# A change to a kernel

A Trainium2 kernel in Tile. Each change is traced through the code before it is run; then its result is given, and at the end why.

## The inputs

From the reference program:

~~~python
D_MODEL = 1024
BATCH = 1
SEQ = 512
DEPTH = 1
PLE_DIM = 256
RET_HEADS = 4
RET_QK_DIM = 256
RET_V_DIM = 512
RET_CHUNK = 128
MLA_HEADS = 8
MLA_NOPE_DIM = 128
MLA_ROPE_DIM = 64
MLA_QK_DIM = MLA_NOPE_DIM + MLA_ROPE_DIM
MLA_V_DIM = 128
MLA_Q_LORA = 384
MLA_KV_LORA = 256
ATTN_BLOCK = 128
D_FF = 4 * D_MODEL
ROPE_BASE = 10000.0
RMS_EPS = 1e-6
RET_QK_W = RET_HEADS * RET_QK_DIM
RET_V_W = RET_HEADS * RET_V_DIM
MLA_V_W = MLA_HEADS * MLA_V_DIM
IN_SIZES = (RET_QK_W, RET_QK_W, RET_V_W, RET_V_W, MLA_Q_LORA, MLA_KV_LORA, MLA_ROPE_DIM, D_MODEL, D_MODEL)
IN_WIDTH = sum(IN_SIZES)
kernel_name = "hybrid_retention_mla_gated_block"
_drawn_inputs = setup_inputs
def setup_inputs(seed: int = 0) -> dict:
    key = jax.random.key(seed)
    ks = jax.random.split(key, 24)
    def dense(k, shape, fan_in):
        return jax.random.normal(k, shape, jnp.float32) * (fan_in ** -0.5)
    def gain(k, n):
        return 1.0 + 0.05 * jax.random.normal(k, (DEPTH, n), jnp.float32)
    x = jax.random.normal(ks[0], (BATCH, SEQ, D_MODEL), jnp.float32)
    p = jax.random.normal(ks[1], (DEPTH, BATCH, SEQ, PLE_DIM), jnp.float32)
    offset = jax.random.randint(ks[2], (BATCH, 1), 0, 1024, dtype=jnp.int32)
    positions = offset + jnp.arange(SEQ, dtype=jnp.int32)[None, :]
    return {
        "x": x,
        "p": p,
        "positions": positions,
        "norm_mix": gain(ks[3], D_MODEL),
        "w_in": dense(ks[4], (DEPTH, D_MODEL, IN_WIDTH), D_MODEL),
        "ret_norm": gain(ks[5], RET_V_W),
        "q_lat_norm": gain(ks[6], MLA_Q_LORA),
        "kv_lat_norm": gain(ks[7], MLA_KV_LORA),
        "w_uq": dense(ks[8], (DEPTH, MLA_Q_LORA, MLA_HEADS * MLA_QK_DIM), MLA_Q_LORA),
        "w_ukv": dense(ks[9], (DEPTH, MLA_KV_LORA, MLA_HEADS * (MLA_NOPE_DIM + MLA_V_DIM)), MLA_KV_LORA),
        "q_norm": gain(ks[10], MLA_QK_DIM),
        "k_norm": gain(ks[11], MLA_QK_DIM),
        "w_br": dense(ks[12], (DEPTH, RET_V_W, D_MODEL), RET_V_W),
        "w_bm": dense(ks[13], (DEPTH, MLA_V_W, D_MODEL), MLA_V_W),
        "w_o": dense(ks[14], (DEPTH, D_MODEL, D_MODEL), D_MODEL),
        "norm_mlp": gain(ks[15], D_MODEL),
        "w_up": dense(ks[16], (DEPTH, D_MODEL, D_FF), D_MODEL),
        "w_down": dense(ks[17], (DEPTH, D_FF, D_MODEL), D_FF),
        "norm_ple": gain(ks[18], D_MODEL),
        "w_ple_gate": dense(ks[19], (DEPTH, D_MODEL, D_MODEL), D_MODEL),
        "w_ple": dense(ks[20], (DEPTH, PLE_DIM, D_MODEL), PLE_DIM),
    }
def setup_inputs(seed=0):
    import zlib
    import numpy as np
    out = dict(_drawn_inputs(seed))
    spreads = {}
    factors = {'ret_norm': 14.997,
     'q_lat_norm': 8.0,
     'kv_lat_norm': 8.0,
     'q_norm': 8.0,
     'k_norm': 8.0,
     'norm_ple': 61.116,
     'norm_mlp': 3.755}
    for name, (base, spread) in spreads.items():
        noise = np.random.default_rng([zlib.crc32(name.encode()), seed]).standard_normal(out[name].shape)
        drawn = base * np.exp(spread * noise) if base else spread * noise
        out[name] = __import__('jax').numpy.asarray(drawn.astype(out[name].dtype))
    for name, factor in factors.items():
        out[name] = (out[name] * factor).astype(out[name].dtype)
    return out
~~~

## The kernel

This version passes the check below.

~~~python
from contextlib import ExitStack
import numpy as np
import concourse.bass as bass
import concourse.tile as tile
from concourse import mybir
from concourse._compat import with_exitstack
F32 = mybir.dt.float32
F32R = mybir.dt.float32r
I32 = mybir.dt.int32
AF = mybir.ActivationFunctionType
ALU = mybir.AluOpType
AX = mybir.AxisListType
P = 128
S = 512
D = 1024
RH, RQK, RV = 4, 256, 512
MH, NOPE, ROPE, VD = 8, 128, 64, 128
QL, KVL = 384, 256
QKD = NOPE + ROPE
DFF = 4096
EPS = 1e-6
O_RQ, O_RK, O_RV, O_RG, O_CQ, O_CKV, O_KR, O_GR, O_GM = 0, 1024, 2048, 4096, 6144, 6528, 6784, 6848, 7872
G_MIX, G_RET, G_QL, G_KVL, G_QN, G_QA, G_QB, G_KN, G_KR, G_MLP, G_PLE, G_N = (
    0, 8, 24, 27, 29, 30, 31, 32, 33, 34, 42, 50)
C_ID, C_MASK, C_IND, C_INVR, C_INVM, C_SGN, C_N = 0, 128, 256, 260, 261, 262, 263
NDYN, NW, NRAW, AHEAD = 63, 3, 3, 1
def _tiles(w, rows, cols):
    m = w[rows][:, cols]
    nk = m.shape[0] // P
    return m.reshape(nk, P, m.shape[1]).transpose(1, 0, 2).reshape(P, nk * m.shape[1])
def _rng(a, n):
    return np.arange(a, a + n)
def chunk_specs():
    spec = {}
    def add(key, name, rows, cols):
        spec[key] = (len(rows) // P * len(cols), lambda w: _tiles(w[name], rows, cols))
    half = ROPE // 2
    cat = np.concatenate
    kr = cat([_rng(O_KR, half), _rng(O_KR + half, half), _rng(O_KR + half, half), _rng(O_KR, half)])
    first = cat([_rng(O_CKV, KVL), kr])
    full = _rng(0, D)
    for k in range(8):
        add(("a1", k), "w_in", _rng(k * P, P), first)
    for n in range(3):
        add(("cq", n), "w_in", full, _rng(O_CQ + n * P, P))
    for h in range(MH):
        spec["kq", h] = (2 * P + 3 * P, lambda w, h=h: cat([
            _tiles(w["w_ukv"], _rng(0, KVL), _rng(h * 256, P)), _tiles(w["w_uq"], _rng(0, QL), _rng(h * QKD, P))], axis=1))
    for p in range(4):
        add(("v", p), "w_ukv", _rng(0, KVL), cat([_rng(h * 256 + P, P) for h in (2 * p, 2 * p + 1)]))
    for gq in range(2):
        ac = cat([_rng((4 * gq + i) * QKD + NOPE, half) for i in range(4)])
        add(("qr", gq), "w_uq", _rng(0, QL), cat([ac, ac + half]))
    for n in range(8):
        add(("gr", n), "w_in", full, _rng(O_GR + n * P, P))
        for k in range(2):
            add(("gm", n, k), "w_in", _rng(k * S, S), _rng(O_GM + n * P, P))
        for key, name in (("bm", "w_bm"), ("o", "w_o"), ("pg", "w_ple_gate")):
            add((key, n), name, full, _rng(n * P, P))
    for h in range(RH):
        for key, o in (("rq", O_RQ), ("rk", O_RK)):
            for n in range(2):
                if h:
                    add((key, h, n), "w_in", full, _rng(o + h * RQK + n * P, P))
                else:
                    for k in range(2):
                        add((key, h, n, k), "w_in", _rng(k * S, S), _rng(o + h * RQK + n * P, P))
        for k in range(4):
            add(("rv", h, k), "w_in", _rng(2 * k * P, 2 * P), _rng(O_RV + h * RV, RV))
            add(("rg", h, k), "w_in", full, _rng(O_RG + h * RV + k * P, P))
            add(("br", h, k), "w_br", _rng(h * RV, RV), _rng(2 * k * P, 2 * P))
    for gg in range(2):
        for n in range(16):
            add(("up", gg, n), "w_up", full, _rng((16 * gg + n) * P, P))
        for n in range(8):
            for k in range(2):
                add(("dn", gg, n, k), "w_down", _rng((16 * gg + 8 * k) * P, D), _rng(n * P, P))
    for n in range(2):
        add(("ple", n), "w_ple", _rng(0, 256), _rng(4 * n * P, 4 * P))
    return spec
def constants():
    c = np.zeros((P, C_N), np.float32)
    c[:, C_ID:C_ID + P] = np.eye(P)
    c[:, C_MASK:C_MASK + P] = np.where(np.tril(np.ones((P, P))) > 0, 0.0, -1e30)
    for i in range(4):
        c[32 * i:32 * i + 32, C_IND + i] = 1.0
    c[:, C_INVR] = 10000.0 ** (-np.arange(128, dtype=np.float64) / 128)
    c[:, C_INVM] = np.tile(10000.0 ** (-np.arange(32, dtype=np.float64) / 32), 4)
    c[64:96, C_SGN] = -1.0
    c[96:128, C_SGN] = 1.0
    log_g = np.log1p(-np.exp2(-5.0 - np.arange(RH)))
    diff = (np.arange(640) - 128)[None, :] - np.arange(P)[:, None]
    dec = np.where(diff >= 0, np.exp(np.maximum(diff, 0)[None] * log_g[:, None, None]), 0.0) * RQK ** -0.5
    return c, dec.astype(np.float32)
@with_exitstack
def trunk_layer(ctx: ExitStack, tc: tile.TileContext, xT, pT, pos, gains, const, decay, wstream, outT):
    nc = tc.nc
    cpool = ctx.enter_context(tc.tile_pool(name="cpool", bufs=1))
    dyn = ctx.enter_context(tc.tile_pool(name="dyn", bufs=NDYN))
    wpool = ctx.enter_context(tc.tile_pool(name="wpool", bufs=NW))
    small = ctx.enter_context(tc.tile_pool(name="small", bufs=3))
    psum = ctx.enter_context(tc.tile_pool(name="psum", bufs=8, space=bass.MemoryType.PSUM))
    TT, STT, TS = nc.vector.tensor_tensor, nc.vector.scalar_tensor_tensor, nc.vector.tensor_scalar
    ACT = nc.scalar.activation
    def MM(*a, **k):
        return tc.keep_in_program_order(nc.tensor.matmul(*a, **k))
    def T(name, dtype=F32):
        return dyn.tile([P, S], dtype, tag="t", name=name)
    def B(name):
        return psum.tile([P, S], F32, tag="ps", name=name)
    def sm(name, m=4, keep=False):
        return small.tile([P, m], F32, tag=name if keep else f"s_{name}", name=name, bufs=1 if keep else 2)
    cst = cpool.tile([P, C_N], F32, tag="cst", name="cst")
    gn = cpool.tile([P, G_N], F32, tag="gn", name="gn")
    ones = cpool.tile([P, 32], F32, tag="ones", name="ones")
    maskr = cpool.tile([P, 3 * P], F32R, tag="maskr", name="maskr")
    identr = cpool.tile([P, P], F32R, tag="identr", name="identr")
    ath = cpool.tile([P, 1408], F32R, tag="ath", name="ath")
    atl = cpool.tile([P, 1408], F32R, tag="atl", name="atl")
    ident = cst[:, C_ID:C_ID + P]
    def g(col):
        return gn[:, col:col + 1]
    def at(j):
        o, n = ((640, 512), (256, 384), (1152, 256), (0, 256))[j]
        return ath[:, o:o + n], atl[:, o:o + n]
    spec = chunk_specs()
    offset, o = {}, 0
    for key, (width, _) in spec.items():
        offset[key] = o
        o += P * width
    steps, wt = [], {}
    def step(key, fn, *args):
        steps.append((key, fn, args))
    def load_chunk(key):
        width, o = spec[key][0], offset[key]
        nm = "_".join(str(x) for x in key)
        raw = wpool.tile([P, width], F32, tag="wraw", name="wr_" + nm, padded_shape=[P, 1024], bufs=NRAW)
        nc.sync.dma_start(raw, wstream[o:o + P * width].rearrange("(p c) -> p c", p=P))
        hi = wpool.tile([P, width], F32R, tag="whi", name="wh_" + nm, padded_shape=[P, 1024])
        lo = wpool.tile([P, width], F32R, tag="wlo", name="wl_" + nm, padded_shape=[P, 1024])
        ACT(hi, raw, AF.Copy)
        TT(lo, raw, hi.bitcast(F32), op=ALU.subtract)
        wt[key] = (hi, lo)
    def run_steps():
        order = list(dict.fromkeys(k for k, _, _ in steps if k is not None))
        assert set(order) == set(spec), set(order) ^ set(spec)
        rank = {k: i for i, k in enumerate(order)}
        loaded = len(wt)
        for key, fn, args in steps:
            if key is not None:
                while loaded < min(len(order), rank[key] + 1 + AHEAD):
                    load_chunk(order[loaded])
                    loaded += 1
                fn(wt[key], *args)
            else:
                fn(*args)
    def mm3(ps, stat, mov, first, last):
        (sh, sl), (mh, ml) = stat, mov
        MM(ps, sl, mh, start=first, stop=False)
        MM(ps, sh, ml, start=False, stop=False)
        MM(ps, sh, mh, start=False, stop=last)
    def cut(pair, a, n=P):
        return pair[0][:, a:a + n], pair[1][:, a:a + n]
    def split(src, name, scale=None, hi=None, lo=None):
        hi = T(name + "h", F32R) if hi is None else hi
        lo = T(name + "l", F32R) if lo is None else lo
        if scale is None:
            ACT(hi, src, AF.Copy)
            TT(lo, src, hi.bitcast(F32), op=ALU.subtract)
        else:
            ACT(hi, src, AF.Copy, scale=scale)
            STT(lo, src, scale, hi.bitcast(F32), op0=ALU.mult, op1=ALU.subtract)
        return hi, lo
    def proj(ps, acts, w, base=0, stride=P, k0=0, k1=None):
        n = len(acts)
        for k in range(k0, n if k1 is None else k1):
            mm3(ps, cut(w, base + (k - k0) * stride), acts[k], k == 0, k == n - 1)
        return ps
    def rsqrt(y, a, m):
        t = sm(f"nt{m}", m)
        TS(y.bitcast(I32), a.bitcast(I32), 1, None, op0=ALU.logical_shift_right)
        TS(y.bitcast(I32), y.bitcast(I32), -1, 0x5F3759DF, op0=ALU.mult, op1=ALU.add)
        for _ in range(3):
            TT(t, y, y, op=ALU.mult)
            STT(t, t, -0.5, a, op0=ALU.mult, op1=ALU.mult)
            STT(y, t, 1.5, y, op0=ALU.add, op1=ALU.mult)
    def stats(st, sq, rows=P, mov=None, first=True, last=True):
        mov = ones[0:rows, 0:1] if mov is None else mov
        for b in range(4):
            MM(st[:, b], sq[0:rows, b * P:b * P + P], mov, start=first and b == 0, stop=last and b == 3,
               skip_group_check=True)
    def blocks(ps, c):
        return ps[:, 0:4 * c].rearrange("p (b c) -> p b c", c=c)
    def bcast(ps, col):
        for b in range(4):
            MM(ps[:, b * P:b * P + P], col(b).to_broadcast((P, P)), ident, is_transpose=True, start=b == 0,
               stop=b == 3, skip_group_check=True)
        return ps
    V = {}
    nc.scalar.dma_start(gn, gains)
    posi = dyn.tile([P, S], I32, tag="t", name="posi")
    nc.gpsimd.dma_start(cst, const)
    nc.gpsimd.dma_start(posi, pos.partition_broadcast(P))
    xs, xg = [], []
    for k in range(8):
        t = T(f"x{k}")
        nc.sync.dma_start(t, xT[:, k])
        xs.append(t)
        if k < 3:
            load_chunk(("a1", k))
            xg.append(split(t, f"xg{k}", g(G_MIX + k)))
    nc.vector.memset(ones, 1.0)
    nc.vector.memset(ath[:, 0:P].bitcast(F32), 0.0)
    nc.vector.memset(atl[:, 0:P].bitcast(F32), 0.0)
    nc.vector.memset(maskr.bitcast(F32), 0.0)
    def first_products(w, k):
        if k == 0:
            V["pA"] = [B(f"pA{n}") for n in range(3)]
        if k >= 3:
            xg.append(split(xs[k], f"xg{k}", g(G_MIX + k)))
        for n in range(3):
            mm3(V["pA"][n], cut(w, n * P), xg[k], k == 0, k == 7)
        ACT(xs[k], xs[k], AF.Square)
        if k:
            TT(xs[0], xs[0], xs[k], op=ALU.add)
    def latent_kv():
        V["ckv"] = [split(V["pA"][n], f"ckv{n}", g(G_KVL + n)) for n in range(2)]
        sq = [T(f"sqkv{n}") for n in range(2)]
        for n in range(2):
            ACT(sq[n], V["pA"][n], AF.Square)
        sqk, kz = T("sqkr"), T("kz")
        ACT(sqk[0:ROPE], V["pA"][2][0:ROPE], AF.Square)
        ACT(kz, V["pA"][2], AF.Copy, scale=g(G_KR))
        TT(sq[0], sq[0], sq[1], op=ALU.add)
        V.update(sqkv=sq[0], sqkr=sqk, kz=kz)
    def latent_q(w, n):
        ps = proj(B(f"pcq{n}"), xg, w)
        V.setdefault("cq", []).append(split(ps, f"cq{n}", g(G_QL + n)))
        sq = T(f"sqcq{n}")
        ACT(sq, ps, AF.Square)
        if n:
            TT(V["sqcq"], V["sqcq"], sq, op=ALU.add)
        else:
            V["sqcq"] = sq
    def mean_rsqrt(name, st, n):
        a, r = sm(name + "a"), sm(name, keep=True)
        TS(a, st.rearrange("p b c -> p (b c)"), 1.0 / n, EPS, op0=ALU.mult, op1=ALU.add)
        rsqrt(r, a, 4)
        return r, a
    def x_stats():
        st = blocks(B("stx"), 1)
        stats(st, xs[0])
        V["rx"], _ = mean_rsqrt("rx", st, D)
        V["rx2"] = sm("rx2", keep=True)
        TT(V["rx2"], V["rx"], V["rx"], op=ALU.mult)
    def kv_stats():
        rx, rx2 = V["rx"], V["rx2"]
        pr = bcast(B("prx"), lambda b: rx[:, b:b + 1])
        V["rbc"] = T("rbc")
        ACT(V["rbc"], pr, AF.Copy)
        ps = B("stkv")
        st = blocks(ps, 2)
        stats(st[:, :, 0:1], V["sqkv"], last=False)
        stats(st[:, :, 1:2], V["sqkr"], ROPE, first=False)
        akv, rkv, rho = sm("akv"), sm("rkv"), sm("rho", keep=True)
        TT(akv, st[:, :, 0], rx2, op=ALU.mult)
        TS(akv, akv, 1.0 / KVL, EPS, op0=ALU.mult, op1=ALU.add)
        rsqrt(rkv, akv, 4)
        TT(rho, akv, rkv, op=ALU.mult)
        TT(rkv, rkv, rx, op=ALU.mult)
        V["f2"], V["f1"] = (sm(n, 16, keep=True).rearrange("p (b c) -> p b c", c=4) for n in ("f2", "f1"))
        V["skr"] = sm("skr", keep=True)
        for i in range(2):
            TT(V["f2"][:, :, i], rkv, rkv, op=ALU.mult)
            nc.vector.tensor_copy(V["f1"][:, :, i], rkv)
        TT(V["skr"], st[:, :, 1], rx2, op=ALU.mult)
        V["rho"] = rho
    def q_stats():
        st = blocks(B("stcq"), 1)
        stats(st, V["sqcq"])
        acq, rcq = sm("acq"), sm("rcq")
        TT(acq, st[:, :, 0], V["rx2"], op=ALU.mult)
        TS(acq, acq, 1.0 / QL, EPS, op0=ALU.mult, op1=ALU.add)
        rsqrt(rcq, acq, 4)
        TT(rcq, rcq, V["rx"], op=ALU.mult)
        for i in (2, 3):
            TT(V["f2"][:, :, i], rcq, rcq, op=ALU.mult)
            TS(V["f1"][:, :, i], rcq, QKD ** -0.5, None, op0=ALU.mult)
    def trig(name, posf, inv):
        ang, kf, c_, s_ = T(name + "a"), T(name + "k"), T(name + "c"), T(name + "s")
        TS(ang, posf, inv, None, op0=ALU.mult)
        TS(kf, ang, 1.0 / (2 * np.pi), 12582912.0, op0=ALU.mult, op1=ALU.add)
        TS(kf, kf, 12582912.0, None, op0=ALU.subtract)
        rest = 2 * np.pi
        for bits in (7, 7, 7, 0):
            e = np.floor(np.log2(rest))
            part = float(np.float32(rest))
            if bits:
                part = float(np.floor(rest / 2.0 ** (e - bits + 1)) * 2.0 ** (e - bits + 1))
            STT(ang, kf, -part, ang, op0=ALU.mult, op1=ALU.add)
            rest -= part
        TS(ang, ang, 3.1415925, -3.1415925, op0=ALU.min, op1=ALU.max)
        return ang, c_, s_
    def mask_parts():
        ACT(maskr[:, P:2 * P], cst[:, C_MASK:C_MASK + P], AF.Copy)
        ACT(identr, ident, AF.Copy)
    def sincos(ang, c_, s_):
        tc.keep_in_program_order(ACT(s_, ang, AF.Sin))
        tc.keep_in_program_order(ACT(c_, ang, AF.Sin, scale=0.5))
        ACT(c_, c_, AF.Square)
        TS(c_, c_, -2.0, 1.0, op0=ALU.mult, op1=ALU.add)
        return c_, s_
    def angles():
        posf = T("posf")
        nc.vector.tensor_copy(posf, posi)
        V["posf"] = posf
        V["am"] = trig("tm", posf, cst[:, C_INVM:C_INVM + 1])
    def tables():
        V["cm"], V["sn"] = sincos(*V["am"])
    def ret_angles():
        V["ar"] = trig("tr", V["posf"], cst[:, C_INVR:C_INVR + 1])
    def ret_sincos():
        V["cr"], V["sr"] = sincos(*V["ar"])
    def ret_tables():
        for key in ("cr", "sr"):
            TT(V[key], V[key], V["rbc"], op=ALU.mult)
    def rotary_key():
        prh = bcast(B("prho"), lambda b: V["rho"][:, b:b + 1])
        t1, t2, kr, kz = T("t1"), T("t2"), T("krot"), V["kz"]
        TT(t1[0:64], kz[0:64], V["cm"][0:64], op=ALU.mult)
        STT(t2[0:64], kz[64:128], cst[64:128, C_SGN:C_SGN + 1], V["sn"][64:128], op0=ALU.mult, op1=ALU.mult)
        TT(t1[0:64], t1[0:64], t2[0:64], op=ALU.add)
        TT(kr[0:64], t1[0:64], prh[0:64], op=ALU.mult)
        TT(kr[64:128], t1[0:64], prh[0:64], op=ALU.mult)
        V["kp"] = split(kr, "kp")
    H = [dict() for _ in range(MH)]
    zm, mo = [None] * 8, [None] * MH
    def kq_head(w, h):
        for key, acts, base, gain in (("k", V["ckv"], 0, G_KN), ("q", V["cq"], 2 * P, G_QN)):
            ps = proj(B(f"p{key}{h}"), acts, w, base)
            H[h][key] = split(ps, f"{key}{h}", g(gain))
            H[h]["sq" + key] = T(f"sq{key}{h}")
            ACT(H[h]["sq" + key], ps, AF.Square)
    def value_pair(w, p):
        v = []
        for bb in range(2):
            ps = B(f"pv{p}{bb}")
            hi, lo = T(f"v{p}{bb}h", F32R), T(f"v{p}{bb}l", F32R)
            for i in range(2):
                b = 2 * bb + i
                for k in range(2):
                    c = slice(i * 256, i * 256 + 256)
                    mm3(ps[:, c], cut(V["ckv"][k], b * P), cut(w, k * 256, 256), k == 0, k == 1)
            for i in range(2):
                b = 2 * bb + i
                c = slice(i * 256, i * 256 + 256)
                v.append(split(ps[:, c], None, V["f1"][:, b, 0:1], hi=hi[:, c], lo=lo[:, c]))
        H[2 * p]["v"] = [cut(x, 0) for x in v]
        H[2 * p + 1]["v"] = [cut(x, P) for x in v]
    def query_rotary(w, gq):
        cm, sn = V["cm"], V["sn"]
        pa = proj(B(f"pqa{gq}"), V["cq"], w, 0, 2 * P)
        pb = proj(B(f"pqb{gq}"), V["cq"], w, P, 2 * P)
        sa, sb = T(f"sa{gq}"), T(f"sb{gq}")
        ACT(sa, pa, AF.Square)
        ACT(sb, pb, AF.Square)
        o1, o2, t1, t2 = T(f"o1{gq}"), T(f"o2{gq}"), T(f"qt1{gq}"), T(f"qt2{gq}")
        STT(o1, pa, g(G_QA), cm, op0=ALU.mult, op1=ALU.mult)
        STT(t2, pa, g(G_QA), sn, op0=ALU.mult, op1=ALU.mult)
        STT(t1, pb, g(G_QB), sn, op0=ALU.mult, op1=ALU.mult)
        STT(o2, pb, g(G_QB), cm, op0=ALU.mult, op1=ALU.mult)
        TT(o1, o1, t1, op=ALU.subtract)
        TT(o2, o2, t2, op=ALU.add)
        TT(sa, sa, sb, op=ALU.add)
        h1, l1 = split(o1, f"qr1{gq}")
        h2, l2 = split(o2, f"qr2{gq}")
        for i in range(4):
            t = dyn.tile([P, S], F32R, tag="qp", name=f"qp{gq}{i}", bufs=6)
            for j, srct in enumerate((h1, h2, l1, l2)):
                nc.sync.dma_start(t[32 * j:32 * j + 32].bitcast(F32), srct[32 * i:32 * i + 32].bitcast(F32))
            H[4 * gq + i]["qp"] = t
        V["sa"] = sa
    def rotary_stats(gq):
        st = blocks(B(f"sqr{gq}"), 4)
        stats(st, V["sa"], mov=cst[:, C_IND:C_IND + 4])
        for i in range(2):
            ad = sm(f"ad{i}", 16).rearrange("p (b c) -> p b c", c=4)
            for c in range(2):
                nc.vector.tensor_copy(ad[:, :, c], V["skr"])
            TT(ad[:, :, 2:4], st[:, :, 2 * i:2 * i + 2], V["f2"][:, :, 2:4], op=ALU.mult)
            V["ad", 2 * gq + i] = ad
    def pair_sums(p):
        ps = B(f"sums{p}")
        for i, (h, key) in enumerate(((2 * p, "sqk"), (2 * p + 1, "sqk"), (2 * p, "sqq"), (2 * p + 1, "sqq"))):
            MM(ps[32 * i:32 * i + 32], ones, H[h][key], start=True, stop=True, tile_position=(0, 32 * i),
               skip_group_check=True)
        V["sums", p] = T(f"sums{p}")
        ACT(V["sums", p], ps, AF.Copy)
    def pair_stats(p):
        sums, ps = V["sums", p], B(f"st{p}")
        for b in range(4):
            MM(ps[:, b * P:b * P + P], sums[:, b * P:b * P + P], ident, is_transpose=True, start=b == 0, stop=b == 3,
               skip_group_check=True)
        st = ps.rearrange("p (b c r) -> p b c r", b=4, r=32)[:, :, :, 0]
        a, r, nsc = sm("ha", 16), sm("hr", 16), sm("nsc", 8)
        ab, rb = (t.rearrange("p (b c) -> p b c", c=4) for t in (a, r))
        nb = nsc.rearrange("p (b c) -> p b c", c=2)
        TT(ab, st, V["f2"], op=ALU.mult)
        TT(ab, ab, V["ad", p], op=ALU.add)
        TS(a, a, 1.0 / QKD, EPS, op0=ALU.mult, op1=ALU.add)
        rsqrt(r, a, 16)
        TT(rb, rb, V["f1"], op=ALU.mult)
        TS(nb, rb[:, :, 2:4], -1.0, None, op0=ALU.mult)
        for i in range(2):
            H[2 * p + i].update(rk=rb[:, :, i:i + 1], rq=rb[:, :, 2 + i:3 + i], nsc=nb[:, :, i])
    def head_factor(h):
        d = H[h]
        pb = bcast(B(f"pbk{h}"), lambda b: d["rk"][:, b])
        d["kf"] = T(f"kf{h}")
        ACT(d["kf"], pb, AF.Copy)
    def scores(h):
        d = H[h]
        (qh, ql), (kh, kl), (kph, kpl), qp = d["q"], d["k"], V["kp"], d["qp"]
        pr = wpool.tile([P, 1280], F32, tag="prob", name=f"p{h}", bufs=2)
        mx, ng, sums, rs = sm("mx"), sm("ng"), sm("sums"), sm("rs")
        cols = []
        for b in range(4):
            N, used = max(256, (b + 1) * P), (b + 1) * P
            bs = slice(b * P, b * P + P)
            ps = B(f"sc{h}{b}")
            MM(ps[:, 0:N], ql[:, bs], kh[:, 0:N], start=True, stop=False)
            MM(ps[:, 0:N], qh[:, bs], kl[:, 0:N], start=False, stop=False)
            MM(ps[:, 0:N], qp[:, bs], kpl[:, 0:N], start=False, stop=False)
            MM(ps[:, 0:N], qp[:, bs], kph[:, 0:N], start=False, stop=False)
            MM(ps[:, 0:N], qh[:, bs], kh[:, 0:N], start=False, stop=False)
            if b:
                MM(ps[:, N - 256:N], identr, maskr[:, 0:256], start=False, stop=True)
            else:
                MM(ps[:, 0:256], identr, maskr[:, P:P + 256], start=False, stop=True)
            o = b * (b + 1) // 2 * P
            p = pr[:, o:o + used]
            nc.vector.tensor_tensor_reduce(out=p, in0=ps[:, 0:used], in1=d["kf"][:, 0:used], scale=1.0, scalar=-3e38,
                                           op0=ALU.mult, op1=ALU.max, accum_out=mx[:, b:b + 1])
            cols.append(p)
        for b0, b1 in ((0, 2), (2, 4)):
            TT(ng[:, b0:b1], mx[:, b0:b1], d["nsc"][:, b0:b1], op=ALU.mult)
            for b in range(b0, b1):
                ACT(cols[b], cols[b], AF.Exp, bias=ng[:, b:b + 1], scale=d["rq"][:, b], accum_out=sums[:, b:b + 1])
            nc.vector.reciprocal(rs[:, b0:b1], sums[:, b0:b1])
            for b in range(b0, b1):
                TS(cols[b], cols[b], rs[:, b:b + 1], None, op0=ALU.mult)
        d["p"] = cols
    def transposes(h):
        pr = H[h]["p"]
        for nm, js, dst in (("a", (3, 1), 128), ("b", (0,), 640), ("c", (2,), 1152)):
            ps = B(f"pt{h}{nm}")
            o = 0
            for j in js:
                for b in range(j, 4):
                    MM(ps[:, o:o + P], pr[b][:, j * P:j * P + P], ident, is_transpose=True, start=o == 0,
                       stop=j == js[-1] and b == 3, skip_group_check=True)
                    o += P
            split(ps[:, 0:o], None, hi=ath[:, dst:dst + o], lo=atl[:, dst:dst + o])
    def attend(h):
        ps = B(f"mo{h}")
        for j in range(4):
            N = max(256, (4 - j) * P)
            mm3(ps[:, S - N:S], H[h]["v"][j], at(j), j == 0, j == 3)
        mo[h] = T(f"mo{h}")
        ACT(mo[h], ps, AF.Copy)
    gate_ps = {}
    def gate_m(w, n, half):
        if half == 0:
            gate_ps[n] = B(f"gm{n}")
        proj(gate_ps[n], xg, w, k0=4 * half, k1=4 * half + 4)
        if half == 1:
            zm[n] = T(f"zm{n}")
            TT(zm[n], gate_ps[n], V["rbc"], op=ALU.mult)
    def mo_split(h):
        mo[h] = split(mo[h], f"mos{h}")
    def branch_m(w, n):
        ps = proj(B(f"bm{n}"), mo, w)
        tc.keep_in_program_order(ACT(zm[n], zm[n], AF.Sigmoid))
        TT(zm[n], zm[n], ps, op=ALU.mult)
    ret, sgr, mixed = [None] * 8, [None] * 8, [None] * 8
    R = [dict(rog=[None] * 4, og=[]) for _ in range(RH)]
    def ret_qk(w, h, key, n, half=None):
        d = R[h]
        if half is None:
            ps = proj(B(f"{key}{h}{n}"), xg, w)
        else:
            if half == 0:
                d["half"] = B(f"{key}{h}{n}")
            ps = proj(d["half"], xg, w, k0=4 * half, k1=4 * half + 4)
            if half == 0:
                return
        a, b = T(f"{key}a{h}{n}"), T(f"{key}b{h}{n}")
        TT(a, ps, V["cr"] if n == 0 else V["sr"], op=ALU.mult)
        TT(b, ps, V["sr"] if n == 0 else V["cr"], op=ALU.mult)
        if n == 0:
            d[key] = (a, b)
        else:
            a0, b0 = d[key]
            TT(a0, a0, a, op=ALU.subtract)
            TT(b0, b0, b, op=ALU.add)
            d[key] = (split(a0, f"{key}x{h}"), split(b0, f"{key}y{h}"))
    def ret_v(w, h, kk):
        d = R[h]
        if kk == 0:
            d["pv"] = [B(f"rv{h}{b}") for b in range(4)]
        for k in range(2):
            for b in range(4):
                mm3(d["pv"][b], cut(xg[2 * kk + k], b * P), cut(w, k * 512, 512), kk + k == 0, kk == 3 and k == 1)
        if kk == 3:
            d["v"] = [split(d["pv"][b], f"rv{h}{b}", V["rx"][:, b:b + 1]) for b in range(4)]
    def ret_scores(h):
        d = R[h]
        dec = cpool.tile([P, 640], F32, tag="dec", name=f"dec{h}")
        tc.keep_in_program_order(nc.sync.dma_start(dec, decay[h]))
        for j in range(4):
            N = max(256, (4 - j) * P)
            ps = B(f"rs{h}{j}")
            for c in range(2):
                mm3(ps[:, 0:N], cut(d["rk"][c], j * P), cut(d["rq"][c], S - N, N), c == 0, c == 1)
            s32 = T(f"s{h}{j}")
            d0 = P + S - N - j * P
            TT(s32[:, 0:N], ps[:, 0:N], dec[:, d0:d0 + N], op=ALU.mult)
            split(s32[:, 0:N], None, hi=at(j)[0], lo=at(j)[1])
    def ret_attend(h):
        d = R[h]
        for m in range(4):
            ps = B(f"ro{h}{m}")
            for j in range(4):
                N = max(256, (4 - j) * P)
                mm3(ps[:, S - N:S], cut(d["v"][j], m * P), at(j), j == 0, j == 3)
            t, sq = T(f"og{h}{m}"), T(f"sqo{h}{m}")
            ACT(t, ps, AF.Copy, scale=g(G_RET + 4 * h + m))
            d["og"].append(t)
            ACT(sq, ps, AF.Square)
            if m:
                TT(d["sq"], d["sq"], sq, op=ALU.add)
            else:
                d["sq"] = sq
    def ret_stats(h):
        st = blocks(B(f"so{h}"), 1)
        stats(st, R[h]["sq"])
        R[h]["r"], _ = mean_rsqrt(f"ro{h}", st, RV)
    def ret_factor(h):
        r = R[h]["r"]
        R[h]["bc"] = bcast(B(f"pbo{h}"), lambda b: r[:, b:b + 1])
        for m in range(4):
            TT(R[h]["og"][m], R[h]["og"][m], R[h]["bc"], op=ALU.mult)
    def ret_gate(w, h, m):
        ps = proj(B(f"rg{h}{m}"), xg, w)
        z, sg = T(f"z{h}{m}"), T(f"sg{h}{m}")
        TT(z, ps, V["rbc"], op=ALU.mult)
        tc.keep_in_program_order(ACT(sg, z, AF.Sigmoid))
        TT(z, z, sg, op=ALU.mult)
        R[h]["rog"][m] = z
    def ret_gated(h):
        d = R[h]
        for m in range(4):
            TT(d["og"][m], d["og"][m], d["rog"][m], op=ALU.mult)
            d["rog"][m] = split(d["og"][m], f"rog{h}{m}")
    def branch_r(w, h, half):
        for i in range(2):
            n = 2 * half + i
            ps = proj(B(f"br{h}{n}"), R[h]["rog"], w, i * P, 2 * P)
            if h == 0:
                ret[n] = T(f"ret{n}")
                ACT(ret[n], ps, AF.Copy)
            else:
                TT(ret[n], ret[n], ps, op=ALU.add)
    def gate_r(w, n):
        ps = proj(B(f"gr{n}"), xg, w)
        sgr[n] = T(f"gr{n}")
        TT(sgr[n], ps, V["rbc"], op=ALU.mult)
        ACT(sgr[n], sgr[n], AF.Sigmoid)
    def mix(n):
        TT(ret[n], ret[n], sgr[n], op=ALU.mult)
        TT(ret[n], ret[n], zm[n], op=ALU.add)
        mixed[n] = split(ret[n], f"mix{n}")
    x2, x2g, x3g, pw = [], [], [], []
    f = [[], []]
    def square_sum(key, t, name):
        sq = T(name)
        ACT(sq, t, AF.Square)
        if key in V:
            TT(V[key], V[key], sq, op=ALU.add)
        else:
            V[key] = sq
    def out_proj(w, n):
        t = T(f"xr{n}")
        nc.sync.dma_start(t, xT[:, n])
        ps = proj(B(f"wo{n}"), mixed, w)
        TT(t, t, ps, op=ALU.add)
        x2.append(t)
        x2g.append(split(t, f"x2g{n}", g(G_MLP + n)))
        square_sum("sq2", t, f"sq2{n}")
    def token_stats(name, key):
        st = blocks(B("st" + name), 1)
        stats(st, V[key])
        V["r" + name], _ = mean_rsqrt("r" + name, st, D)
    def token_factor(name):
        pb = bcast(B("pb" + name), lambda b: V["r" + name][:, b:b + 1])
        V["bc" + name] = T("bc" + name)
        ACT(V["bc" + name], pb, AF.Copy)
    up_ps = {}
    def up(w, gg, n):
        up_ps[gg, n] = proj(B(f"up{gg}{n}"), x2g, w)
    def up_out(gg, n):
        u = T(f"u{gg}{n}")
        STT(u, up_ps[gg, n], 0.0, V["bcx2"], op0=ALU.max, op1=ALU.mult)
        ACT(u, u, AF.Square)
        f[gg].append(split(u, f"f{gg}{n}"))
    def down(w, gg, n, k2):
        if k2 == 0:
            V["dn"] = B(f"dn{gg}{n}")
        ps = V["dn"]
        for k in range(8):
            mm3(ps, cut(w, k * P), f[gg][8 * k2 + k], k2 + k == 0, k2 == 1 and k == 7)
        if k2 == 1:
            TT(x2[n], x2[n], ps, op=ALU.add)
            if gg == 1:
                x3g.append(split(x2[n], f"x3g{n}", g(G_PLE + n)))
                square_sum("sq3", x2[n], f"sq3{n}")
    def ple_in():
        V["pp"] = []
        for k in range(2):
            t = T(f"p{k}")
            nc.sync.dma_start(t, pT[:, k])
            V["pp"].append(split(t, f"pp{k}"))
    def ple(w, half):
        for i in range(4):
            ps = proj(B(f"pw{half}{i}"), V["pp"], w, i * P, 4 * P)
            t = T(f"pw{half}{i}")
            ACT(t, ps, AF.Copy)
            pw.append(t)
    pg_ps = {}
    def ple_gate(w, n, cuts=1):
        N = S // cuts
        pg_ps[n] = []
        for c in range(cuts):
            ps = B(f"pg{n}{c}")
            for k in range(8):
                mm3(ps[:, 0:N], cut(w, k * P), cut(x3g[k], c * N, N), k == 0, k == 7)
            pg_ps[n].append(ps[:, 0:N])
    def ple_out(n):
        N = S // len(pg_ps[n])
        z = T(f"zg{n}")
        for c, ps in enumerate(pg_ps[n]):
            cs = slice(c * N, c * N + N)
            TT(z[:, cs], ps, V["bcx3"][:, cs], op=ALU.mult)
            ACT(z[:, cs], z[:, cs], AF.Sigmoid)
            TT(z[:, cs], z[:, cs], pw[n][:, cs], op=ALU.mult)
            TT(z[:, cs], z[:, cs], x2[n][:, cs], op=ALU.add)
            nc.sync.dma_start(outT[n * P:n * P + P, cs], z[:, cs])
    fillers = [(("gm", n, half), gate_m, n, half) for n in range(8) for half in range(2)]
    fillers.append((None, ret_tables))
    fillers += [((key, 0, n, half), ret_qk, 0, key, n, half) for key in ("rq", "rk") for n in range(2) for half in range(2)]
    def fill(n=1):
        for _ in range(n):
            if fillers and fillers[0][0] is None:
                step(*fillers.pop(0))
            if fillers:
                step(*fillers.pop(0))
    for k in range(8):
        step(("a1", k), first_products, k)
    step(None, latent_kv)
    step(("cq", 0), latent_q, 0)
    step(None, x_stats)
    step(None, angles)
    step(("cq", 1), latent_q, 1)
    step(None, kv_stats)
    step(None, tables)
    step(("cq", 2), latent_q, 2)
    fill(2)
    step(None, rotary_key)
    step(None, q_stats)
    step(("v", 0), value_pair, 0)
    step(("qr", 0), query_rotary, 0)
    step(("kq", 0), kq_head, 0)
    step(None, mask_parts)
    step(("kq", 1), kq_head, 1)
    step(None, rotary_stats, 0)
    fill(1)
    step(None, pair_sums, 0)
    step(None, ret_angles)
    fill(1)
    step(None, pair_stats, 0)
    step(None, ret_sincos)
    fill(2)
    step(None, head_factor, 0)
    step(None, head_factor, 1)
    for h in range(MH):
        p, more = h // 2, h + 2 < MH
        step(None, scores, h)
        if h % 2 == 0:
            if more:
                step(("kq", h + 2), kq_head, h + 2)
            else:
                fill(2)
            if h:
                step(None, attend, h - 1)
            if more:
                step(("kq", h + 3), kq_head, h + 3)
            else:
                fill(1)
            if h == 2:
                step(("qr", 1), query_rotary, 1)
            step(None, transposes, h)
            if h == 2:
                step(None, rotary_stats, 1)
            fill(1)
        else:
            if more:
                step(None, pair_sums, p + 1)
                step(("v", p + 1), value_pair, p + 1)
                step(None, pair_stats, p + 1)
            else:
                fill(1)
            step(None, attend, h - 1)
            fill(1)
            step(None, transposes, h)
            if more:
                step(None, head_factor, h + 1)
                step(None, head_factor, h + 2)
            fill(1)
        for i in range(3 if h >= 6 else 0):
            step(None, mo_split, 3 * (h - 6) + i)
    fill(1)
    step(None, attend, MH - 1)
    step(None, mo_split, MH - 2)
    fill(len(fillers))
    step(None, mo_split, MH - 1)
    for n in range(8):
        step(("bm", n), branch_m, n)
    for h in range(RH):
        for key in ("rq", "rk"):
            for n in range(2 if h else 0):
                step((key, h, n), ret_qk, h, key, n)
        for k in range(4):
            step(("rv", h, k), ret_v, h, k)
        step(None, ret_scores, h)
        gates = [(("rg", h, m), ret_gate, h, m) for m in range(4)]
        if h == 0:
            for _ in range(2):
                step(*gates.pop(0))
        else:
            for k in range(4):
                step(("br", h - 1, k), branch_r, h - 1, k)
        step(None, ret_attend, h)
        step(*gates.pop(0))
        step(None, ret_stats, h)
        step(*gates.pop(0))
        step(None, ret_factor, h)
        for gt in gates:
            step(*gt)
        step(None, ret_gated, h)
    for n in range(3):
        step(("gr", n), gate_r, n)
    for k in range(4):
        step(("br", RH - 1, k), branch_r, RH - 1, k)
        step(None, mix, 2 * k)
        for n in (2 * k + 3, 2 * k + 4):
            if n < 8:
                step(("gr", n), gate_r, n)
        step(None, mix, 2 * k + 1)
    for n in range(8):
        step(("o", n), out_proj, n)
    for gg in range(2):
        for n in range(16):
            step(("up", gg, n), up, gg, n)
            if (gg, n) == (0, 0):
                step(None, token_stats, "x2", "sq2")
            elif (gg, n) == (0, 1):
                step(None, token_factor, "x2")
                step(None, up_out, 0, 0)
                step(None, up_out, 0, 1)
            else:
                step(None, up_out, gg, n)
        if gg == 1:
            step(None, ple_in)
        for n in range(8):
            for k in range(2):
                step(("dn", gg, n, k), down, gg, n, k)
    step(("ple", 0), ple, 0)
    step(("pg", 0), ple_gate, 0)
    step(None, token_stats, "x3", "sq3")
    step(("ple", 1), ple, 1)
    step(None, token_factor, "x3")
    step(None, ple_out, 0)
    for n in range(1, 8):
        step(("pg", n), ple_gate, n, 2 if n == 7 else 1)
        step(None, ple_out, n)
    run_steps()
def _host(inputs):
    x = np.asarray(inputs["x"])[0]
    w = {k: np.asarray(inputs[k])[0] for k in ("w_in", "w_uq", "w_ukv", "w_br", "w_bm", "w_o", "w_up", "w_down", "w_ple_gate", "w_ple")}
    v = {k: np.asarray(inputs[k])[0] for k in ("norm_mix", "ret_norm", "q_lat_norm", "kv_lat_norm", "q_norm", "k_norm", "norm_mlp", "norm_ple")}
    def cols(a):
        return np.ascontiguousarray(a.reshape(-1, P).T)
    qa, qb = v["q_norm"][128:160], v["q_norm"][160:192]
    ka, kb = v["k_norm"][128:160], v["k_norm"][160:192]
    gains = np.concatenate([
        cols(v["norm_mix"]), cols(v["ret_norm"]), cols(v["q_lat_norm"]), cols(v["kv_lat_norm"]),
        v["q_norm"][:128, None], np.tile(qa, 4)[:, None], np.tile(qb, 4)[:, None],
        v["k_norm"][:128, None], np.concatenate([ka, kb, kb, ka])[:, None],
        cols(v["norm_mlp"]), cols(v["norm_ple"])], axis=1)
    const, dec = constants()
    stream = np.concatenate([fn(w).reshape(-1) for _, fn in chunk_specs().values()])
    return {
        "xT": np.ascontiguousarray(x.T.reshape(8, P, S).transpose(1, 0, 2)),
        "pT": np.ascontiguousarray(np.asarray(inputs["p"])[0, 0].T.reshape(2, P, S).transpose(1, 0, 2)),
        "pos": np.ascontiguousarray(np.asarray(inputs["positions"])[0]),
        "gains": np.ascontiguousarray(gains),
        "const": const,
        "decay": dec,
        "wstream": stream,
    }
def kernel(**inputs):
    import concourse.bacc as _bacc
    from concourse.bass_utils import run_bass_kernel_spmd as _run
    arrays = _host(inputs)
    nc = _bacc.Bacc("TRN2", target_bir_lowering=False, num_devices=1)
    args = [nc.dram_tensor(n, a.shape, mybir.dt.from_np(a.dtype), kind="ExternalInput").ap() for n, a in arrays.items()]
    args.append(nc.dram_tensor("outT", (D, S), F32, kind="ExternalOutput").ap())
    with tile.TileContext(nc) as tc:
        trunk_layer(tc, *args)
    r = _run(nc, [arrays], core_ids=[0])
    return np.ascontiguousarray(r.results[0]["outT"].T)[None]
~~~

## The check

Each version is built for the chip and then run in the instruction-level simulator with its race detector on. The run must end, and the outputs must be finite and agree with the reference within bounds. A version can fail by a data race, a semaphore race, a deadlock, NaN or inf, wrong values, a read of memory that it has not written, or a refusal by the build. The simulator fills memory that was never written with NaN and refuses most reads of bytes that still belong to an earlier tile. Tile gives a tile its slot at its first write; tiles of one tag take their slots in the order in which the code first writes them, while other ready work may be reordered; a deadlock over slots is found when the kernel is built.

## Change 1, to the kernel above

~~~diff
--- before.py
+++ after.py
@@ -23,7 +23,7 @@
 G_MIX, G_RET, G_QL, G_KVL, G_QN, G_QA, G_QB, G_KN, G_KR, G_MLP, G_PLE, G_N = (
     0, 8, 24, 27, 29, 30, 31, 32, 33, 34, 42, 50)
 C_ID, C_MASK, C_IND, C_INVR, C_INVM, C_SGN, C_N = 0, 128, 256, 260, 261, 262, 263
-NDYN, NW, NRAW, AHEAD = 63, 3, 3, 1
+NDYN, NW, NRAW, AHEAD, EARLY = 63, 3, 3, 1, 1
 def _tiles(w, rows, cols):
     m = w[rows][:, cols]
     nk = m.shape[0] // P
@@ -52,9 +52,12 @@
         ac = cat([_rng((4 * gq + i) * QKD + NOPE, half) for i in range(4)])
         add(("qr", gq), "w_uq", _rng(0, QL), cat([ac, ac + half]))
     for n in range(8):
-        add(("gr", n), "w_in", full, _rng(O_GR + n * P, P))
         for k in range(2):
             add(("gm", n, k), "w_in", _rng(k * S, S), _rng(O_GM + n * P, P))
+            if n < EARLY:
+                add(("gr", n, k), "w_in", _rng(k * S, S), _rng(O_GR + n * P, P))
+        if n >= EARLY:
+            add(("gr", n), "w_in", full, _rng(O_GR + n * P, P))
         for key, name in (("bm", "w_bm"), ("o", "w_o"), ("pg", "w_ple_gate")):
             add((key, n), name, full, _rng(n * P, P))
     for h in range(RH):
@@ -571,12 +574,22 @@
                 ACT(ret[n], ps, AF.Copy)
             else:
                 TT(ret[n], ret[n], ps, op=ALU.add)
-    def gate_r(w, n):
-        ps = proj(B(f"gr{n}"), xg, w)
+    def gate_r(w, n, half=None):
+        if half is None:
+            ps = proj(B(f"gr{n}"), xg, w)
+        else:
+            if half == 0:
+                gate_ps["r", n] = B(f"gr{n}")
+            ps = proj(gate_ps["r", n], xg, w, k0=4 * half, k1=4 * half + 4)
+            if half == 0:
+                return
         sgr[n] = T(f"gr{n}")
         TT(sgr[n], ps, V["rbc"], op=ALU.mult)
-        ACT(sgr[n], sgr[n], AF.Sigmoid)
+        if half is None:
+            ACT(sgr[n], sgr[n], AF.Sigmoid)
     def mix(n):
+        if n < EARLY:
+            ACT(sgr[n], sgr[n], AF.Sigmoid)
         TT(ret[n], ret[n], sgr[n], op=ALU.mult)
         TT(ret[n], ret[n], zm[n], op=ALU.add)
         mixed[n] = split(ret[n], f"mix{n}")
@@ -658,6 +671,7 @@
     fillers = [(("gm", n, half), gate_m, n, half) for n in range(8) for half in range(2)]
     fillers.append((None, ret_tables))
     fillers += [((key, 0, n, half), ret_qk, 0, key, n, half) for key in ("rq", "rk") for n in range(2) for half in range(2)]
+    fillers += [(("gr", n, half), gate_r, n, half) for n in range(EARLY) for half in range(2)]
     def fill(n=1):
         for _ in range(n):
             if fillers and fillers[0][0] is None:
@@ -683,13 +697,13 @@
     step(None, mask_parts)
     step(("kq", 1), kq_head, 1)
     step(None, rotary_stats, 0)
-    fill(1)
+    fill(2)
     step(None, pair_sums, 0)
     step(None, ret_angles)
     fill(1)
     step(None, pair_stats, 0)
     step(None, ret_sincos)
-    fill(2)
+    fill(3)
     step(None, head_factor, 0)
     step(None, head_factor, 1)
     for h in range(MH):
@@ -709,9 +723,9 @@
             if h == 2:
                 step(("qr", 1), query_rotary, 1)
             step(None, transposes, h)
+            fill(1)
             if h == 2:
                 step(None, rotary_stats, 1)
-            fill(1)
         else:
             if more:
                 step(None, pair_sums, p + 1)
@@ -739,30 +753,25 @@
         for key in ("rq", "rk"):
             for n in range(2 if h else 0):
                 step((key, h, n), ret_qk, h, key, n)
+        for k in range(4 if h else 0):
+            step(("br", h - 1, k), branch_r, h - 1, k)
         for k in range(4):
             step(("rv", h, k), ret_v, h, k)
         step(None, ret_scores, h)
-        gates = [(("rg", h, m), ret_gate, h, m) for m in range(4)]
-        if h == 0:
-            for _ in range(2):
-                step(*gates.pop(0))
-        else:
-            for k in range(4):
-                step(("br", h - 1, k), branch_r, h - 1, k)
+        step(("rg", h, 0), ret_gate, h, 0)
+        step(("rg", h, 1), ret_gate, h, 1)
         step(None, ret_attend, h)
-        step(*gates.pop(0))
+        step(("rg", h, 2), ret_gate, h, 2)
         step(None, ret_stats, h)
-        step(*gates.pop(0))
+        step(("rg", h, 3), ret_gate, h, 3)
         step(None, ret_factor, h)
-        for gt in gates:
-            step(*gt)
         step(None, ret_gated, h)
-    for n in range(3):
+    for n in range(EARLY, EARLY + 2):
         step(("gr", n), gate_r, n)
     for k in range(4):
         step(("br", RH - 1, k), branch_r, RH - 1, k)
         step(None, mix, 2 * k)
-        for n in (2 * k + 3, 2 * k + 4):
+        for n in (EARLY + 2 * k + 2, EARLY + 2 * k + 3):
             if n < 8:
                 step(("gr", n), gate_r, n)
         step(None, mix, 2 * k + 1)
~~~

### Trace

**Step 1: hunks.**
- `EARLY = 1`: a Python constant.
- `chunk_specs`: `("gr",0)` becomes `("gr",0,0)` and `("gr",0,1)`. Stream offsets move.
- `gate_r`: optional half, bank kept in `gate_ps["r", n]`, sigmoid only when `half is None`. `mix` applies it for n < 1.
- `fillers`: two more entries. `fill(1)`→`fill(2)`, `fill(2)`→`fill(3)`.
- h == 2: `fill(1)` moves ahead of `rotary_stats, 1`.
- Retention loop: `branch_r(h-1)` moves ahead of `ret_v(h)`. For h > 0 two gates now precede `ret_attend`.
- Final loop: `gr` indices start at EARLY.

Tags touched are `t` (63 slots), `ps` (8 banks) and `wraw/whi/wlo`.

**Step 2: keys and offsets.** Could `assert set(order) == set(spec)` fire? The fillers give `("gr",0,0)` and `("gr",0,1)`. `range(1, 3)` gives 1 and 2. The loop gives k=0: 3, 4; k=1: 5, 6; k=2: 7, with 8 cut by `n < 8`; k=3: none. Every key appears once. `_host` and the kernel both walk `chunk_specs()`, so offsets agree. A half chunk is 4·128 = 512 columns, inside the padded 1024. `mix(2k+1)` needs `sgr[1]` at k=0, `sgr[3]` at k=1, `sgr[5]` at k=2 and `sgr[7]` at k=3; each `gr` step is earlier.

**Step 3: arithmetic of the split gate.** Half 0 runs `k0=0, k1=4`, with start at k == 0 only. Half 1 runs k 4 to 7, with weights at `(k - k0) * stride` = 0..384 and stop at k == 7. One group has one start, so the bank's written-bits are cleared once, which is what the Trainium skill's PSUM page asks of an accumulation chain. `gate_ps["r",0]` cannot collide with the integer keys. `gate_r` half 1 stores the raw gate times `rbc`, and `mix(0)` applies Sigmoid once. For n ≥ 1, `half is None` applies it once and `mix` skips it. Values are unchanged.

**Step 4: filler schedule.** There are 26 keyed fillers plus `ret_tables`. Running counts: fill(2)→2, fill(2)→4, fill(1)→5, fill(3)→8; h=0→9, h=1→11, h=2→12, h=3→14, h=4→15, h=5→17, h=6→21, h=7→24, then 25, and `fill(len(fillers))` takes the 26th. `ret_tables` pops with filler 17, after `ret_sincos` and `kv_stats`, so `cr`, `sr` and `rbc` exist. Filler 25 is gr half 0 and filler 26 is half 1, with `attend(7)` and `mo_split(6)` between. One held bank leaves seven. gm halves also stay open across a score step; scores use a bank at a time and each is drained by `tensor_tensor_reduce`.

**Step 5: `t` slots up to h=2.** Does the earlier `zm` allocation overflow 63? After `latent_q(2)`: xg 16, ckv 4, cq 6, sqcq, kz, rbc, cm/sn 2, posf = 32. After zm0, kp, v0, sa and heads 0 and 1: 50; sa goes, zm1 comes. `pair_sums` drops four squares after a peak of 51. With cr/sr, zm2, zm3, kf0 and kf1: 51. h=0: scores frees 5 (46), two `kq_head` add 12: 58. h=1: 53, sums 54, 50, v1 54, sums freed 53, mo0 54, zm4 55, two kf: 57. h=2: 52, kq4 58, mo1 59, v0 freed 55, kq5 61.

**Step 6: `query_rotary(1)` at 61.** The same point before the change stood at 60, with one `zm` fewer. In code order the six tiles sa, sb, o1, t2, t1, o2 would need 67. Is that a deadlock? Slots are given in first-write order, but ready work without a new `t` tile may go ahead.
- sa takes 62 and sb 63. `TT(sa, sa, sb)` needs no new tile and frees sb. o1 takes 63.
- t2 waits. The next matmuls are `transposes(2)` (ath/atl, no `t`), then the moved `fill(1)`, which is gm5 half 1. These write the bank opened by filler 11 and need no `t`; only the later `zm[5]` write does, and it queues behind.
- Then `stats(st, V["sa"], ...)` runs and sa is freed. t2 takes 63.
- t1 waits. The next matmuls are `scores(3)`. It reads q3, k3, kp, qp3 and kf3, all written, and allocates only `prob`, small and `ps`. `prob` has two buffers, and head 1's went free at `transposes(1)`. Banks held meanwhile are pb and gm5; six remain. Its matmuls free q3 and k3, and its reductions kf3: five slots.
- t1 and o2 follow, cm/sn go, then h1, l1, h2, l2 fit.

**Step 7: is anything in that chain hidden behind a blocked tile?** gm5 half 1's weights load through `wraw/whi/wlo`, and `AHEAD` emits that load before `query_rotary`. kq and qr weights are released by finished matmuls. The ath rewrite in `transposes(2)` waits on `attend(1)`, which is earlier on the tensor queue. The `ad0`/`ad1` tags have two slots for two calls. qp3 came from `query_rotary(0)`. Nothing in the chain first-writes a `t` tile, so the cycle does not close. The chain is longer than before the change.

**Step 8: `t` slots after h=2.** In code order: 60 after `rotary_stats(1)` with zm5; h=3 ends at 59 with zm6; h=4: 54, kq6 60, mo3 61, v1 freed 57, then kq7's k part 60, and its q projection is the last reader of cq, freeing six. h=5 ends at 52 with zm7. At the end of the attention part: xg 16, rbc 1, cr/sr 2, zm 8, rq/rk 8, mo 16, sgr0 1 = 52. None reaches 63.

**Step 9: retention reorder.** Does `branch_r(h-1)` read finished data? `R[h-1]["rog"]` holds the pairs from `ret_gated(h-1)`, earlier in code. At h=1 the live set is base 28, rog 8, qk 8 = 44, ret 8 = 52, then rog goes (44). `ret_v` returns it to 52; scores drop 8; two gates, og 4 and sq add 7. This stays below 63, and moving the branch earlier lowers the pressure. For `ps`, `ret_v` holds four banks, opened after the branch banks are drained.

**Step 10: gates.** For each h, m = 0..3 all precede `ret_gated`, which reads every `rog[m]`. Each `z` is written by `TT(z, ps, V["rbc"], ...)` before use. The new Sigmoid is an in-place SBUF operand on the scalar engine, legal and tracked by Tile; a function-set change costs time only, since the Trainium skill says the back end puts a table load before an activation that needs it.

**Step 11: forecast.** No wrong value, unwritten read or key mismatch was found. The riskiest access is the first write of `t1` in `query_rotary(1)`: it now needs `scores(3)` to run ahead, whose matmuls are the last readers of q3 and k3 and whose `nc.vector.tensor_tensor_reduce(... in1=d["kf"][:, 0:used] ...)` is the last reader of kf3; these open the slots. The remaining risk is a build-time slot deadlock there. The forecast is a pass.

Verdict before the run: it passes the check (chance of passing: 77 in 100).

### Result

The version passed the check.

## Why change 1 passed

A near version deadlocked:

~~~text
DeadlockException: Deadlock detected!
Tile sa1_1478 (needed by I-1480, InstActivation from kernel.py::368) is waiting for a slot of tag 't' of pool 'dyn' (bufs=61); all of that tag's slots are held by ckv0h_277, ckv0l_278, ckv1h_281, ckv1l_282, cq0h_325, cq0l_326, cq1h_398, cq1l_399, cq2h_483, cq2l_484, k3h_1046, k3l_1047, k4h_1380, k4l_1381, k5h_1430, k5l_1431, kf3_1297, kph_542, kpl_543, mo0_1244, mo1_1415, q3h_1062, q3l_1063, q4h_1396, q4l_1397, q5h_1446, q5l_1447, rbc_410, sqk4_1384, sqk5_1434, sqq4_1400, sqq5_1450, tmc_357, tms_358, trc_818, trs_819, v10h_1169, v10l_1170, v11h_1188, v11l_1189, xg0h_89, xg0l_90, xg1h_101, xg1l [cut]
[cut]
~~~

From that version to this one:

~~~diff
--- before.py
+++ after.py
@@ -24,5 +24,5 @@
     0, 8, 24, 27, 29, 30, 31, 32, 33, 34, 42, 50)
 C_ID, C_MASK, C_IND, C_INVR, C_INVM, C_SGN, C_N = 0, 128, 256, 260, 261, 262, 263
-NDYN, NW, NRAW, AHEAD, EARLY = 61, 3, 3, 1, 1
+NDYN, NW, NRAW, AHEAD, EARLY = 63, 3, 3, 1, 1
 def _tiles(w, rows, cols):
     m = w[rows][:, cols]
@@ -754,21 +754,16 @@
             for n in range(2 if h else 0):
                 step((key, h, n), ret_qk, h, key, n)
+        for k in range(4 if h else 0):
+            step(("br", h - 1, k), branch_r, h - 1, k)
         for k in range(4):
             step(("rv", h, k), ret_v, h, k)
         step(None, ret_scores, h)
-        gates = [(("rg", h, m), ret_gate, h, m) for m in range(4)]
-        if h == 0:
-            for _ in range(2):
-                step(*gates.pop(0))
-        else:
-            for k in range(4):
-                step(("br", h - 1, k), branch_r, h - 1, k)
+        step(("rg", h, 0), ret_gate, h, 0)
+        step(("rg", h, 1), ret_gate, h, 1)
         step(None, ret_attend, h)
-        step(*gates.pop(0))
+        step(("rg", h, 2), ret_gate, h, 2)
         step(None, ret_stats, h)
-        step(*gates.pop(0))
+        step(("rg", h, 3), ret_gate, h, 3)
         step(None, ret_factor, h)
-        for gt in gates:
-            step(*gt)
         step(None, ret_gated, h)
     for n in range(EARLY, EARLY + 2):
~~~

The tightest place is `query_rotary(1)`. The extra fillers put `zm4` before it, so 61 tiles of tag `t` are live when `sa` is first written. `NDYN, NW, NRAW, AHEAD, EARLY = 63, 3, 3, 1, 1` leaves exactly two slots, for `sa` and `sb`. Then `TT(sa, sa, sb)` needs no new slot, `rotary_stats(1)` can read `V["sa"]`, and the matmuls of `scores(3)`, kept behind it by `keep_in_program_order`, can run. That frees `q3`, `k3` and `kf3`.

The near version has 61 slots. Its message shows tile `sa1_1478` waiting with all 61 held. Forty listed tiles before the `xg` entries, sixteen `xg` tiles and, likely past the cut, `zm0` to `zm4` make 61. `q3`, `k3` and `kf3` are among the holders. `scores(3)` cannot release them, because its matmuls stand behind the `stats` matmul that needs `sa`.

Of the differing lines only the `NDYN` line matters at that point; the retention reorder comes much later. With 62 slots `sb` would find none (not run). The rule, that a tile gets its slot at first write in code order, is stated in the check; the matmul order comes from the code.

On a chip. No chip run of this version is shown, and a pass in the simulator leaves that open.

The trace in hindsight. The forecast was right. Step 6 decided it: "takes 62 and sb 63" matches the 61 holders in the near message. 

Step 11 placed the main risk at `t1`, which does wait for `scores(3)`. The harder limit, though, is `sb` in the last slot, as step 6's own count shows.

Step 6 leaned on ready work being reordered past blocked tiles. The pass settles that doubt, and the doubts on slots and banks in steps 4, 8 and 9, for the simulator and build only.

To carry over. When fillers that leave live tiles move ahead of a step, recount the pool at that step, and check that every tile needed by the next in-order matmul fits before the work that frees slots.
